# A change to a kernel

A Trainium2 kernel in raw Bass. Each change is traced through the code before it is run; then its result is given, and at the end why.

## The inputs

From the reference program:

~~~python
D_MODEL = 1024
BATCH = 1
SEQ = 256
DEPTH = 2
GRID_W = 64
CTX_LEN = 256
N_HEADS = 8
N_KV_HEADS = 2
HEAD_DIM = 128
Q_PER_KV = N_HEADS // N_KV_HEADS
ROPE_THETA = 10000.0
Q_BLOCK = 128
GLA_HEADS = 4
GLA_DK = D_MODEL // 2 // GLA_HEADS
GLA_DV = D_MODEL // GLA_HEADS
GLA_RANK = 16
GLA_TAU = 16.0
GLA_CHUNK = 64
CONV_CH = D_MODEL
CONV_WIDTH = 31
D_FF = -(-8 * D_MODEL // (3 * 256)) * 256
ALPHA = (2.0 * DEPTH) ** 0.25
BETA = (8.0 * DEPTH) ** -0.25
NORM_EPS = 1e-6
ATT_Q = N_HEADS * HEAD_DIM
ATT_KV = N_KV_HEADS * HEAD_DIM
GLA_K = GLA_HEADS * GLA_DK
GLA_V = GLA_HEADS * GLA_DV
N_BRANCH = 3
MEM_SPLITS = (ATT_KV, ATT_KV, GLA_K, GLA_V, 2 * GLA_RANK)
REST_SPLITS = (ATT_Q, GLA_K, GLA_V, 2 * CONV_CH, N_BRANCH * D_MODEL)
MEM_COLS = sum(MEM_SPLITS)
IN_COLS = MEM_COLS + sum(REST_SPLITS)
D_MIX = D_MODEL
N_MIXERS = 4
D_GROUP = D_MIX // N_MIXERS
MLA_HEADS = 4
MLA_Q_RANK = D_MODEL // 4
MLA_KV_RANK = D_MODEL // 8
MLA_NOPE = 64
MLA_ROPE = 32
CONV_WIDTH_2 = 3
def setup_inputs(seed=0):
    out = dict(first_inputs(seed))
    for name, value in second_inputs(seed + 1).items():
        if name != "x":
            out[name + "_2"] = value
    return out
def setup_inputs(seed=0):
    import zlib
    import numpy as np
    out = dict(_drawn_inputs(seed))
    spreads = {}
    factors = {'ctx': 4.276,
     'c_ctx': 3.286,
     'b_ada': 3.908,
     'q_norm': 38.585,
     'k_norm': 40.969,
     'gla_w_a2': 8.0,
     'gla_b_a': 5.518,
     'gla_norm': 58.639,
     'conv_b_dw': 8.0,
     'conv_ln_g': 35.425,
     'conv_ln_b': 30.262,
     'mla_q_norm_2': 3.652}
    for name, (base, spread) in spreads.items():
        noise = np.random.default_rng([zlib.crc32(name.encode()), seed]).standard_normal(out[name].shape)
        drawn = base * np.exp(spread * noise) if base else spread * noise
        out[name] = jnp.asarray(drawn.astype(out[name].dtype))
    for name, factor in factors.items():
        out[name] = (out[name] * factor).astype(out[name].dtype)
    return out
~~~

## The kernel

This version passes the check below. Parts that the changes do not touch are left out, as marked.

~~~python
import concourse.bass as bass
import numpy as np
from concourse import mybir
from concourse.alu_op_type import AluOpType as ALU
from contextlib import ExitStack
P = 128
D = 1024
KC = D // P
S = 256
QT = S // P
CTX, LAT = 0, 1
DEPTH = 2
EPS = 1e-6
ALPHA = (2.0 * DEPTH) ** 0.25
HEADS, KVH, DH = 8, 2, 128
GH, GDK, GDV, RANK, TAU = 4, 128, 256, 16, 16.0
TAPS = 31
PAD = TAPS // 2
FF = 2816
FC = FF // P
HALF = FC // 2
# ... lines 22 to 30 left out
TILES = 8
SLOTS = 3
ADA_COLS = 256
ADA_CHUNKS = ADA_COLS // P
ADA_GROUPS = 6 * D // ADA_COLS
ADA_LOADS = KC * ADA_CHUNKS // TILES
ADA_FIRST = 2 * D // ADA_COLS
PASS_LOADS = 16 + 2 + 8 + 2 + 8 + 4 + 4 + 3 * 16 + 8 + 8 + 3 * FC
USED = DEPTH * ADA_GROUPS * ADA_LOADS + 3 * PASS_LOADS + (2 + 2 + 8 + 4) + DEPTH * (16 + 8 + 3 * FC)
LOADS = -(-(USED + 2) // SLOTS) * SLOTS
VEC1 = {}
for _name, _n in (("b_ada", 48), ("q_norm", 1), ("k_norm", 1), ("gla_b_a", 8), ("gla_norm", 2), ("conv_b", 8),
                  ("conv_ln_g", 8), ("conv_ln_b", 8), ("ln1_g", 8), ("ln1_b", 8), ("ln2_g", 8), ("ln2_b", 8),
                  ("conv_w", 8 * TAPS)):
    VEC1[_name] = sum(n for _, n in VEC1.values()), _n
N_VEC1 = sum(n for _, n in VEC1.values())
# ... lines 47 to 61 left out
GLR = 32 + RANK
# ... lines 63 to 67 left out
    def up(self, name, k=1):
        self.of[name] = self.of.get(name, 0) + k
        return self.of[name]
    def at(self, name):
        return self.of.get(name, 0)
def spread(units, steps):
    return [[u for k, u in enumerate(units) if k * steps // len(units) == j] for j in range(steps)]
def attention_fill(l, s):
    units = [("qg", c) for c in range(GH)] + [("glr", 0)] + [("vg", c) for c in range(GH)]
# ... lines 77 to 79 left out
def gla_fill(l, s):
    units = [("cy", c) for c in range(KC)]
    if s == LAT:
        units += [("r", c) for c in range(KC)]
    if l == 0:
        groups = [(0, g) for g in range(16, ADA_GROUPS)] + [(1, g) for g in range(4)] if s == CTX else [(1, g) for g in range(14, ADA_GROUPS)]
        units += [("ada", g) for g in groups]
# ... lines 87 to 94 stand in the diff
    U8 = mybir.dt.uint8
    ACT = mybir.ActivationFunctionType
    AXX = mybir.AxisListType.X
    with ExitStack() as ctx:
# ... lines 99 to 106 left out
        h_hi = sb("h_hi", [P, KC, S], F32R)
        h_lo = sb("h_lo", [P, KC, S], F32R)
# ... lines 109 to 141 left out
        Q = view(arena1, 0, HEADS, S)
        K = view(arena1, 2048, KVH, 2 * S)
        V = view(arena1, 3072, 2 * QT, KVH * DH)
        state = view(arena1, 4096, 2, GH, GDV)
        KG = view(arena1, 6144, GH, S)
# ... lines 147 to 149 left out
        CV = view(arena2, KC * (S + 2 * PAD), KC, S)
        W = CV
# ... lines 152 to 154 left out
        glr = view(arena2, pt_at + 8 * S, S)
        assert pt_at + 9 * S <= 8192
        Z = view(arena2, 0, 2 * GH, S)
        DL = view(arena2, 0, 2, GH, S)
        B = view(arena2, 2048, 2 * GH, S)
        A = view(arena2, 4096, GH, QT, S)
# ... lines 161 to 163 left out
        osq = view(arena2, 0, KC, S)
        hsq = view(arena1, 7168, KVH + HEADS, S)
# ... lines 166 to 200 left out
        aux = [ctx.enter_context(nc.psum_tensor(f"aux{i}", [P, 512], F32)) for i in range(4)]
# ... lines 202 to 220 left out
        sems = {name: sem(name) for name in NAMES}
        block = ctx.enter_context(nc.Block())
        class Place:
            def __init__(self):
                self.n = Tally()
                self.tile = 0
                self.bank = 0
                self.split = 0
                self.turn = None
            def value(self, name, base):
                if self.turn is None or not PER_HALF.get(name):
                    return base
                return self.turn * PER_HALF[name] + base
            def up(self, name, k=1):
                return self.value(name, self.n.up(name, k))
            def now(self, name):
                return self.value(name, self.n.at(name))
# ... lines 238 to 245 left out
            def leave(self):
                self.turn = None
                for name, k in PER_HALF.items():
                    if self.n.at(name) != self.start.get(name, 0):
                        assert self.n.at(name) - self.start.get(name, 0) == k, (name, self.n.at(name) - self.start.get(name, 0), k)
                        self.n.up(name, k)
                self.split += self.split - self.first[1]
                self.tile += self.tile - self.first[0]
        PARAMS = 16 * 5
        @block.sync
        def _(sp):
            sp.dma_start(cvec[:, :, :], cvec_in).then_inc(sems["c_landed"], 16)
# ... lines 258 to 266 left out
            with sp.Fori(1, LOADS // SLOTS) as i:
                for s in range(SLOTS):
                    sp.wait_ge(sems["lo_ready"], i * SLOTS + (s + 1 - SLOTS))
# ... lines 270 to 275 left out
        def _(pool):
# ... lines 277 to 282 left out
        def _(pe):
            at = Place()
            n = at.n
            def weight(tiles=1):
                t = at.tile
                at.tile += tiles
                load, k = divmod(t, TILES)
                if k == 0:
                    pe.wait_ge(sems["lo_ready"], at.value("lo_ready", load + 1))
                cols = slice(k * P, (k + tiles) * P)
                return w_hi[:, load % SLOTS, cols], w_lo[:, load % SLOTS, cols], k == 0 and load > 0
            def used(mm, first):
                if first:
                    mm.then_inc(sems["w_used"], 1)
            def bank():
                c = n.up("lin_done")
                if c > 4:
                    pe.wait_ge(sems["lin_evac"], at.value("lin_evac", c - 4))
                return at.next_bank()
            def done(mm):
                mm.then_inc(sems["lin_done"], 1)
            def dense(hi, lo, ready=None, kcs=KC):
                o = bank()[:, 0:S]
                for k in range(kcs):
                    whi, wlo, first = weight()
                    if ready:
                        pe.wait_ge(sems[ready[0]], at.value(ready[0], ready[1] + k + 1))
                    used(pe.matmul(o, whi, hi[:, k, :], start=k == 0, stop=False), first)
# ... lines 311 to 316 stand in the diff
                    whi, wlo, first = weight(2)
                    for tt, o in enumerate(banks):
                        xhi, xlo = h_hi[:, k, tt * P:(tt + 1) * P], h_lo[:, k, tt * P:(tt + 1) * P]
# ... lines 320 to 326 left out
            def ada(group):
                o = bank()
                for k in range(KC):
                    whi, wlo, first = weight(ADA_CHUNKS)
# ... lines 331 to 336 left out
                pe.wait_ge(sems["lin_evac"], at.value("lin_evac", rows_moved))
                for c in range(ADA_CHUNKS):
                    mm = pe.matmul(o[:, 2 * c:2 * c + 2], mod_rows[:, b, c * P:(c + 1) * P], c1("pair")[0:4, :], start=True, stop=True)
# ... lines 340 to 346 stand in the diff
                elif kind == "vg":
                    token_major()
                elif kind == "glr":
                    o = bank()
                    for k in range(KC):
                        a = (l * KC + k) * GLR
                        pe.matmul(o[0:GLR, 0:S], wglr_hi[:, a:a + GLR], h_hi[:, k, :], start=k == 0, stop=False)
                        pe.matmul(o[0:GLR, 0:S], wglr_hi[:, a:a + GLR], h_lo[:, k, :], start=False, stop=False)
                        mm = pe.matmul(o[0:GLR, 0:S], wglr_lo[:, a:a + GLR], h_hi[:, k, :], start=False, stop=k == KC - 1)
                    done(mm)
                else:
                    ada(c)
# ... lines 359 to 365 left out
                        pe.wait_ge(sems["sq_ready"], at.up("sq_ready"))
# ... lines 367 to 437 left out
            def feed_forward(x):
                h0 = n.at("h_ready") - KC
                with pe.Fori(0, 2) as i:
# ... lines 441 to 448 stand in the diff
                        dense(s_hi, s_lo, ("s_ready", s0) if c == 0 else None, kcs=HALF)
                    n.up("r_ready", KC)
                    at.leave()
                for c in range(KC if x is not None else 0):
# ... lines 453 to 459 stand in the diff
                        d, h = divmod(2 * j + k, GH)
# ... lines 461 to 469 stand in the diff
                            unit(l, s, u)
                        pair = [aux[2 * (j % 2)], aux[2 * (j % 2) + 1]]
                        if j < STEPS - 1:
                            pe.wait_ge(sems["lev_ready"], at.up("lev_ready"))
                        if j >= 2:
                            pe.wait_ge(sems["a_copied"], at.value("a_copied", a0 + j - 1))
# ... lines 476 to 502 left out
                    pe.wait_ge(sems["lin_evac"], at.value("lin_evac", n.at("lin_done")))
# ... lines 504 to 526 left out
            for l in range(DEPTH):
                for s in (CTX, LAT):
                    full = l == 0 or s == LAT
                    x = X[:, :, s * S:(s + 1) * S]
                    ready = "h_ready", n.at("h_ready")
                    layernorm(x)
                    if l == 0 and s == CTX:
                        pe.wait_ge(sems["c_ready"], at.up("c_ready", 2))
                        for g in range(ADA_FIRST):
                            ada((0, g))
# ... lines 537 to 554 stand in the diff
                    for j in range(len(heads)):
                        if j >= 2:
                            pe.wait_ge(sems["qk_normed"], at.value("qk_normed", q0 + j - 1))
                        spread_row(aux[1 + j % 2][:, 0:S], heads[j][1]).then_inc(sems["spread_done"], 1)
                        if s == LAT and j >= 1:
                            rotate(heads, j - 1, q0, r0)
                    if s == LAT:
                        rotate(heads, len(heads) - 1, q0, r0)
                        n.up("qk_ready", len(heads))
                        pe.wait_ge(sems["qk_ready"], at.value("qk_ready", n.at("qk_ready")))
                    n.up("qk_normed", len(heads))
                    pe.wait_ge(sems["qk_normed"], at.value("qk_normed", n.at("qk_normed")))
                    if full:
# ... lines 568 to 580 left out
                        for c in range(KC):
                            dense(h_hi, h_lo)
                            dense(s_hi, s_lo)
                            if c == 3:
                                variance(osq)
# ... lines 586 to 594 stand in the diff
                        continue
                    pe.wait_ge(sems["sq_ready"], at.up("sq_ready"))
                    head_rows([("head256", c // 2, osq[:, c, :]) for c in range(KC)])
                    first = KC if s == CTX else 0
# ... lines 599 to 606 left out
                    ready = "s_ready", n.at("s_ready")
# ... lines 608 to 610 left out
                    ready = "h_ready", n.at("h_ready")
# ... lines 612 to 621 left out
            for l in range(DEPTH):
# ... lines 623 to 630 stand in the diff
                    if c == 3:
                        pe.wait_ge(sems["sq_ready"], at.up("sq_ready", 2))
# ... lines 633 to 661 left out
                pe.wait_ge(sems["lin_evac"], at.value("lin_evac", n.at("lin_done")))
# ... lines 663 to 684 left out
                pe.wait_ge(sems["sq_ready"], at.up("sq_ready", 4))
# ... lines 686 to 691 left out
                ready = "s_ready", n.at("s_ready")
# ... lines 693 to 701 left out
        def _(act):
            at = Place()
            n = at.n
            def split_to(load):
                while at.split < load:
                    m = at.split
                    at.split += 1
                    slot, turn = m % SLOTS, m // SLOTS
                    add = 16 * (turn + 1)
                    act.wait_ge(landed[slot], add if at.turn is None else at.turn * (16 * HALF) + add)
                    if m >= SLOTS:
                        act.wait_ge(sems["w_used"], at.value("w_used", m - SLOTS + 1))
                    act.activation(w_hi[:, slot, :], w_raw[:, slot, :], ACT.Copy).then_inc(sems["hi_ready"], 1)
            def arrived(tiles=KC):
                at.tile += tiles
                if tiles:
                    split_to((at.tile - 1) // TILES + 3)
                act.wait_ge(sems["lin_done"], at.up("lin_done"))
                n.up("lin_evac")
                return at.next_bank()
            def moved(ins):
                ins.then_inc(sems["lin_evac"], 1)
            def step(ins):
                ins.then_inc(sems["act_step"], 1)
                act.wait_ge(sems["act_step"], n.up("act_step"))
            def root(b, rows=P, slot=0):
# ... lines 728 to 735 stand in the diff
                    n.up("sq_ready")
            def high_parts(shift=None):
                for c in range(KC):
                    act.wait_ge(sems["t_ready"], at.up("t_ready"))
                    act.activation(h_hi[:, c, :], W[:, c, :], ACT.Identity if shift else ACT.Copy,
                                                   bias=shift(c) if shift else 0.0).then_inc(sems["hi_part"], 1)
# ... lines 742 to 794 left out
            def attention(items, scale, p_tile, pt_tile, high, fill, run):
# ... lines 796 to 814 left out
                def move_output(j):
                    groups, place, _, rows = items[j]
# ... lines 817 to 832 left out
            def ada(l, group):
# ... lines 834 to 836 left out
                moved(act.activation(mod_rows[:, b, :], o[0:4, 0:ADA_COLS], ACT.Copy))
                o = arrived(0)
# ... lines 839 to 845 stand in the diff
                elif kind == "vg":
                    for tt in range(QT):
                        o = arrived(0 if tt else 2 * KC)
                        moved(act.activation(VG[:, tt, 2 * P * c:2 * P * (c + 1)], o[:, 0:2 * P], ACT.Copy))
                elif kind == "cy":
                    o = arrived()
                    buffered(c, "m_ready") if c else n.up("m_ready", KC)
                    moved(act.activation(y_buf[:, c % 2, :], o[:, 0:S], ACT.Copy))
                elif kind == "r":
                    moved(act.activation(rbuf[:, c, :], arrived()[:, 0:S], ACT.Copy))
# ... lines 856 to 862 stand in the diff
                    o = arrived(0)
                    for k in range(2):
                        ins = act.activation(Z[:, 2 * j + k, :], o[:, k * S:(k + 1) * S], ACT.Identity,
                                             bias=v1(l, "gla_b_a", 2 * j + k))
                    moved(ins)
# ... lines 868 to 878 stand in the diff
                            act.activation(DL[:, j % 2], DL[:, j % 2], ACT.Exp, scale=1.0 / TAU).then_inc(sems["lev_exp"], 1)
# ... lines 880 to 883 left out
                src = DL if s == CTX else B[:, :, :].rearrange("p (d h) t -> p d h t", d=2)
                act.activation(DL[:, :, :, :], src[:, :, :, :], ACT.Exp, scale=1.0 / TAU).then_inc(sems["hat_exp"], 1)
# ... lines 886 to 895 left out
                if full:
                    act.wait_ge(sems["m_ready"], at.value("m_ready", n.at("m_ready")))
                    for h in range(GH):
                        o = arrived(0)
                        moved(act.activation(Q[:, 2 * h:2 * h + 2, :], o[:, :].rearrange("p (c t) -> p c t", c=2), ACT.Copy))
            act.wait_ge(sems["c_landed"], 16)
            step(act.activation(cvec[:, :, :], cvec[:, :, :], ACT.Silu))
            act.activation(c_hl[:, :, 0:2], cvec[:, :, :], ACT.Copy).then_inc(sems["c_ready"], 1)
            n.up("c_ready")
            split_to(2)
            def first_modulation():
                for g in range(ADA_FIRST):
                    ada(0, g)
                act.wait_ge(sems["params"], PARAMS)
                act.activation(wglr_hi[:, :], wglr[:, :], ACT.Copy).then_inc(sems["glr_split"], 1)
            for l in range(DEPTH):
                for s in (CTX, LAT):
                    full = l == 0 or s == LAT
                    x = X[:, :, s * S:(s + 1) * S]
                    modulated(l, s, 0, first_modulation if l == 0 and s == CTX else None)
                    if full:
                        n.up("y_ready", KC)
                        for c in range(KC):
                            o = arrived()
                            moved(act.activation(YP[:, c, PAD:PAD + S], o[:, 0:S], ACT.Copy))
# ... lines 921 to 943 stand in the diff
                        else:
                            items = [(1, s_hi[:, h, qt * P:(qt + 1) * P], None, (0, P)) for h in range(HEADS) for qt in range(QT)]
# ... lines 946 to 949 left out
                        for c in range(KC):
                            o = arrived()
                            buffered(c, "m_ready")
# ... lines 953 to 960 stand in the diff
                            act.wait_ge(sems["t_ready"], at.up("t_ready"))
                            act.activation(CV[:, c, :], CV[:, c, :], ACT.Silu, bias=v1(l, "conv_ln_b", c)).then_inc(sems["act_step"], 1)
                            n.up("act_step")
                        cv0 = n.at("act_step") - KC
                        for c in range(KC):
                            moved(act.activation(Q[:, c, :], arrived()[:, 0:S], ACT.Sigmoid))
                            act.wait_ge(sems["act_step"], cv0 + c + 1)
# ... lines 968 to 976 stand in the diff
                    act.wait_ge(sems["lin_evac"], n.at("lin_evac"))
                    act.activation(osq[:, :, :], Q[:, :, :], ACT.Square).then_inc(sems["sq_ready"], 1)
# ... lines 979 to 983 left out
                    act.wait_ge(sems["lin_evac"], n.at("lin_evac"))
# ... lines 985 to 1009 left out
            for l in range(DEPTH):
# ... lines 1011 to 1022 left out
                act.wait_ge(sems["lin_evac"], n.at("lin_evac"))
# ... lines 1024 to 1064 left out
                high_parts()
                feed_forward(None)
                act.wait_ge(sems["r_ready"], n.at("r_ready"))
            rms()
        @block.vector
        def _(dve):
            at = Place()
            n = at.n
            def step(ins):
                ins.then_inc(sems["dve_step"], 1)
                dve.wait_ge(sems["dve_step"], at.up("dve_step"))
            def over(t, k):
                return t.unsqueeze(1).broadcast_to([t.shape[0], k, t.shape[1]])
            def inverse(b, rows=P, slot=0, name="dve_step"):
                dve.wait_ge(sems["std_ready"], at.up("std_ready"))
# ... lines 1080 to 1088 stand in the diff
                dve.wait_ge(sems["mean_done"], at.up("mean_done"))
                for p in range(0, KC, 2):
                    dve.tensor_tensor(dst[:, p:p + 2, :], src[:, p:p + 2, :], over(aux[0][:, 0:S], 2), ALU.subtract).then_inc(sems["xc_ready"], 1)
                    n.up("xc_ready")
            def scale_chunk(src, g, c):
                dve.scalar_tensor_tensor(W[:, c, :], src[:, c, :], g(c), rstd[:, :], ALU.mult, ALU.mult).then_inc(sems["t_ready"], 1)
                n.up("t_ready")
            def low_part(c, shift):
                dve.wait_ge(sems["hi_part"], at.up("hi_part"))
                hi = h_hi[:, c, :].bitcast(F32)
                if shift:
                    dve.scalar_tensor_tensor(h_lo[:, c, :], W[:, c, :], shift(c), hi, ALU.add, ALU.subtract).then_inc(sems["h_ready"], 1)
                    n.up("h_ready")
                else:
                    dve.tensor_tensor(h_lo[:, c, :], W[:, c, :], hi, ALU.subtract).then_inc(sems["h_ready"], 1)
# ... lines 1104 to 1115 left out
                dve.wait_ge(sems["xc_ready"], at.now("xc_ready"))
# ... lines 1117 to 1120 left out
                dve.wait_ge(sems["xc_ready"], at.now("xc_ready"))
# ... lines 1122 to 1138 left out
                    dve.wait_ge(sems["lin_evac"], at.up("lin_evac"))
# ... lines 1140 to 1146 left out
                        dve.wait_ge(sems["lin_evac"], at.up("lin_evac", 2))
# ... lines 1148 to 1155 left out
            CONV_PIECES, PIECE = KC // 2 * PARTS, (TAPS - 1) // PARTS
# ... lines 1157 to 1175 left out
            def attention(items, scale, p_tile, high, fill, run):
                def top(j):
                    groups, bias, sink, qk_scale, _ = items[j]
                    dve.wait_ge(sems["s_done"], at.up("s_done"))
                    st = small[:, j % 2, :]
                    src = aux[j % 2][:, :]
                    if scale is None:
                        src = w2["scores"][:, j % 2, :]
                        step(dve.scalar_tensor_tensor(src, aux[j % 2][:, :], qk_scale, bias, ALU.mult, ALU.add))
                    step(dve.reduce_max(st[:, 0:groups], src.rearrange("p (g k) -> p g k", g=groups), AXX))
                    if sink is not None:
                        dve.tensor_scalar(st[:, 2:2 + groups], st[:, 0:groups], sink, -1.0, ALU.max, ALU.mult).then_inc(sems["nb_ready"], 1)
                        n.up("nb_ready")
                    else:
                        dve.tensor_scalar(st[:, 2:2 + groups], st[:, 0:groups], -1.0 if scale is None else -scale, None, ALU.mult).then_inc(sems["nb_ready"], 1)
                        n.up("nb_ready")
                def normalise(j):
                    groups, _, sink, _, _ = items[j]
# ... lines 1194 to 1199 left out
                    for g in range(groups):
                        p = p_tile[:, j % 2, g * w:(g + 1) * w]
                        ins = dve.tensor_scalar(p, p, st[:, 6 + g:7 + g], None, ALU.mult)
                    ins.then_inc(sems["pn_ready"], 1)
                    n.up("pn_ready")
                def low(j):
                    groups, _, _, _, (hi, lo) = items[j]
                    dve.wait_ge(sems["o_hi"], at.up("o_hi"))
# ... lines 1208 to 1216 stand in the diff
                        low(j - 2)
# ... lines 1218 to 1222 left out
            def modulation():
                for l, g, chunk in pending:
                    dve.wait_ge(sems["lin_evac"], chunk)
# ... lines 1226 to 1231 left out
            def unit(l, u, y0=None):
                kind, c = u
                if kind == "conv":
                    convolve(l, c, y0)
                elif kind == "cy":
                    dve.wait_ge(sems["lin_evac"], at.up("lin_evac"))
                    merge_chunk(c, Q[:, c, :])
                else:
                    n.up("lin_evac", 2 if kind in ("vg", "ada") else 1)
# ... lines 1241 to 1251 stand in the diff
                            src, dst = src[:, ::-1], dst[:, ::-1]
                        ins = dve.tensor_tensor_scan(dst, src, src, 0.0, ALU.add, ALU.bypass)
                step(ins)
                if full:
# ... lines 1256 to 1285 left out
                    def place(j):
                        pair = [aux[2 * (j % 2)], aux[2 * (j % 2) + 1]]
                        dve.wait_ge(sems["gram_done"], g0 + j + 1)
                        if j < 2:
                            kt, qs = (0, P) if j == 0 else (1, 0)
                            dve.tensor_copy(A[:, :, kt, qs:qs + P], pair[0][:, :].rearrange("p (h q) -> p h q", h=GH)).then_inc(sems["a_copied"], 1)
                            n.up("a_copied")
                            return
                        dve.wait_ge(sems["a_copied"], at.now("a_copied"))
                        for kt in range(QT):
                            ins = dve.copy_predicated(A[:, :, kt, kt * P:(kt + 1) * P], over(masks[:, j - 2, :], GH),
# ... lines 1297 to 1304 stand in the diff
                        if j < STEPS - 1:
# ... lines 1306 to 1316 stand in the diff
                        b = B[:, d * GH:(d + 1) * GH, :]
                        ins = dve.tensor_tensor(DL[:, d], b[:, :, a:a + 1].broadcast_to([P, GH, S]), b, ALU.subtract)
                    ins.then_inc(sems["hat_diff"], 1)
                    n.up("hat_diff")
                else:
                    dve.tensor_copy(small[:, 0, 15:16], B[:, 0, 0:1]).then_inc(sems["hat_diff"], 1)
# ... lines 1323 to 1325 left out
                for d in range(2):
                    ins = dve.tensor_tensor(DL[:, d], DL[:, d], t, ALU.mult)
                ins.then_inc(sems["hat_ready"], 1)
# ... lines 1329 to 1342 left out
            for l in range(DEPTH):
                for s in (CTX, LAT):
                    full = l == 0 or s == LAT
                    x = X[:, :, s * S:(s + 1) * S]
                    modulated(l, x, s, 0, 8, first_modulation if l == 0 and s == CTX else None)
                    if full:
# ... lines 1349 to 1351 left out
                        for c in range(KC):
                            dve.wait_ge(sems["lin_evac"], at.up("lin_evac", 2))
                            y = YP[:, c, PAD:PAD + S]
                            dve.tensor_tensor(y, y, gate_buf[:, c % 2, :], ALU.mult).then_inc(sems["y_ready"], 1)
                            n.up("y_ready")
# ... lines 1357 to 1366 stand in the diff
                    base = n.at("qk_normed")
                    def normed(j):
                        t, name = heads[j]
                        dve.wait_ge(sems["spread_done"], at.up("spread_done"))
                        dve.scalar_tensor_tensor(t, t, v1(l, name), aux[1 + j % 2][:, 0:S], ALU.mult, ALU.mult).then_inc(sems["qk_normed"], 1)
                        n.up("qk_normed")
                    def rotated(j):
                        t, _ = heads[j]
# ... lines 1375 to 1378 left out
                        dve.tensor_tensor(t, t, tmp[:, :], ALU.add).then_inc(sems["qk_ready"], 1)
                        n.up("qk_ready")
                        dve.wait_ge(sems["qk_ready"], at.now("qk_ready"))
                    for j in range(len(heads)):
                        normed(j)
                        if s == LAT and j >= 1:
# ... lines 1385 to 1391 stand in the diff
                        else:
                            items = [(1, None, None, None, (s_hi[:, h, qt * P:(qt + 1) * P], s_lo[:, h, qt * P:(qt + 1) * P]))
                                     for h in range(HEADS) for qt in range(QT)]
                        fill = spread(attention_fill(l, s), len(items))
                        pieces = spread([("conv", p) for p in range(piece, CONV_PIECES)], len(items))
                        attention(items, float(DH) ** -0.5, probs, True, [f + p for f, p in zip(fill, pieces)], lambda u: unit(l, u, y0))
                        dve.wait_ge(sems["dve_step"], at.now("dve_step"))
                        dve.tensor_copy(small[:, 0, 15:16], CV[:, 0, 0:1]).then_inc(sems["conv_done"], 1)
                        modulation()
                        centre(CV, CV)
                        for c in range(KC):
                            dve.wait_ge(sems["lin_evac"], at.up("lin_evac", 2))
                            merge_chunk(c, gate_buf[:, c % 2, :], first=True)
                            if c == 3:
                                inverse(aux[1])
                                dve.wait_ge(sems["xc_ready"], at.now("xc_ready"))
                                for k in range(KC):
                                    scale_chunk(CV, lambda k: v1(l, "conv_ln_g", k), k)
                        n.up("lin_evac", KC)
                        for c in range(KC):
# ... lines 1412 to 1419 stand in the diff
                    inverse(aux[0], ROWS, name="row_ready")
# ... lines 1421 to 1435 left out
                        dve.wait_ge(sems["lin_evac"], at.up("lin_evac"))
# ... lines 1437 to 1462 left out
                dve.wait_ge(sems["lin_evac"], at.up("lin_evac", 9))
# ... lines 1464 to 1476 left out
                dve.wait_ge(sems["lin_evac"], at.up("lin_evac", 4))
# ... lines 1478 to 1486 left out
                dve.wait_ge(sems["lin_evac"], at.up("lin_evac", 3 + 2 * MH + 2))
# ... lines 1488 to 1547 left out
        k, v, kg, vg, _, q, qg, r, ca, cg, g_att, g_gla, g_conv = np.split(
            w["w_in"], np.cumsum([256, 256, 512, 1024, 32, 1024, 512, 1024, 1024, 1024, 1024, 1024]), axis=1)
        chunks = {"qg": tiles(qg), "cy": tiles(w["w_conv_o"]), "r": tiles(r), "glr": np.zeros((1, 0, P, P), np.float32),
                  "vg": [token_tiles(vg[:, j * 2 * P:(j + 1) * 2 * P]) for j in range(GH)]}
        def unit(kind, c):
            return ada[c[0]][c[1]] if kind == "ada" else chunks[kind][c]
        for s in (CTX, LAT):
            if l == DEPTH - 1 and s == CTX:
                parts += [tiles(k), token_tiles(v), tiles(kg)] + chunks["vg"]
# ... lines 1557 to 1565 left out
    cq, ckv, kr, gb, gc, uc, up, qs, ks, vs = np.split(
        w["w_in"], np.cumsum([256, 128, 32, 256, 256, 256, 256, 256, 128]), axis=1)
# ... lines 1568 to 1634 left out
        glr = np.zeros((D, GLR), np.float32)
# ... lines 1636 to 1678 left out
~~~

## The check

Each version is built for the chip and then run in the instruction-level simulator with its race detector on. The run must end, and the outputs must be finite and agree with the reference within bounds. A version can fail by a data race, a semaphore race, a deadlock, NaN or inf, wrong values, a read of memory that it has not written, or a refusal by the build. The simulator fills memory that was never written with NaN and refuses most reads of bytes that still belong to an earlier tile.

## Change 1, to the kernel above

~~~diff
--- before.py
+++ after.py
@@ -87,8 +87,10 @@
     return units
 STEPS = 2 * len(LEVELS) + 1
 def gla_steps(l, s):
+    if l == DEPTH - 1 and s == CTX:
+        return [[("kg", 2), ("kg", 3)] + [("vg", c) for c in range(GH)]]
     units = gla_fill(l, s)
-    return [units[:3]] + spread(units[3:], STEPS)
+    return [units[:5]] + spread(units[5:], STEPS)
 def program(nc, stream, xt_in, cvec_in, vec1_in, vec2_in, glr_in, a2_in, const1_in, const2_in, small2_in, mask_in, out):
     F32 = mybir.dt.float32
     F32R = mybir.dt.float32r
@@ -311,6 +313,18 @@
                     pe.matmul(o, whi, lo[:, k, :], start=False, stop=False)
                     mm = pe.matmul(o, wlo, hi[:, k, :], start=False, stop=k == kcs - 1)
                 done(mm)
+            def dense_together(chunks, ready):
+                banks, tiles = [bank() for _ in range(chunks)], [[weight() for _ in range(KC)] for _ in range(chunks)]
+                for k in range(KC):
+                    pe.wait_ge(sems[ready[0]], at.value(ready[0], ready[1] + k + 1))
+                    for c, o in enumerate(banks):
+                        whi, wlo, _ = tiles[c][k]
+                        mm = pe.matmul(o[:, 0:S], whi, h_hi[:, k, :], start=k == 0, stop=False)
+                        used(mm, k == (KC - 1 if c else 0) and tiles[c][0][2])
+                        pe.matmul(o[:, 0:S], whi, h_lo[:, k, :], start=False, stop=False)
+                        mm = pe.matmul(o[:, 0:S], wlo, h_hi[:, k, :], start=False, stop=k == KC - 1)
+                        if k == KC - 1:
+                            done(mm)
             def token_major():
                 banks = [bank(), bank()]
                 for k in range(KC):
@@ -340,7 +354,7 @@
                 done(mm)
             def unit(l, s, u):
                 kind, c = u
-                if kind in ("qg", "r"):
+                if kind in ("qg", "kg", "r"):
                     dense(h_hi, h_lo)
                 elif kind == "cy":
                     dense(s_hi, s_lo, ("s_ready", n.at("s_ready") - KC))
@@ -441,8 +455,9 @@
                     at.enter(i)
                     pe.wait_ge(sems["lin_evac"], at.value("lin_evac", n.at("lin_done")))
                     at.bank = 0
-                    for c in range(2 * HALF):
-                        dense(h_hi, h_lo, ("h_ready", h0) if c == 0 else None)
+                    dense_together(3, ("h_ready", h0))
+                    for c in range(3, 2 * HALF):
+                        dense(h_hi, h_lo)
                     s0 = n.at("s_ready")
                     n.up("s_ready", HALF)
                     for c in range(KC):
@@ -453,7 +468,7 @@
                     pe.wait_ge(sems["r_ready"], n.at("r_ready") - KC + c + 1)
                     mean_chunk(x, c)
             def gla(l, s, full):
-                fill = gla_steps(l, s) if full else None
+                fill = gla_steps(l, s)
                 for j in range(4):
                     o = bank()
                     for k in range(2):
@@ -461,9 +476,9 @@
                         mm = pe.matmul(o[:, k * S:(k + 1) * S], wa2[32 * d:32 * d + RANK, l, h * GDK:(h + 1) * GDK],
                                        glr[32 * d:32 * d + RANK, :], start=True, stop=True)
                     done(mm)
+                for u in fill[0]:
+                    unit(l, s, u)
                 if full:
-                    for u in fill[0]:
-                        unit(l, s, u)
                     a0 = n.at("a_copied")
                     for j in range(STEPS):
                         for u in fill[j + 1]:
@@ -537,18 +552,20 @@
                         pe.wait_ge(sems["glr_split"], at.up("glr_split", 2))
                     n.up("h_ready", KC)
                     if full:
-                        for c in range(2 * KC):
-                            dense(h_hi, h_lo, ready if c == 0 else None)
-                    for c in range(KVH):
-                        dense(h_hi, h_lo, ready if c == 0 else None)
-                    if full:
-                        for c in range(HEADS):
+                        dense_together(3, ready)
+                        for c in range(3, 2 * KC):
                             dense(h_hi, h_lo)
+                        for c in range(KVH + HEADS):
+                            dense(h_hi, h_lo)
+                    else:
+                        dense_together(KVH, ready)
                     token_major()
+                    if not full:
+                        unit(l, s, ("glr", 0))
                     heads = [(K[:, c, s * S:(s + 1) * S], c) for c in range(KVH)] + [(Q[:, c, :], KVH + c) for c in range(HEADS) if full]
                     pe.wait_ge(sems["sq_ready"], at.up("sq_ready"))
                     head_rows([("head128", c, hsq[:, c, :]) for _, c in heads])
-                    for c in range(GH):
+                    for c in range(GH if full else 2):
                         dense(h_hi, h_lo)
                     pe.wait_ge(sems["row_ready"], at.up("row_ready"))
                     q0, r0 = n.at("qk_normed"), n.at("qk_ready")
@@ -586,9 +603,6 @@
                         for c in range(KC):
                             dense(h_hi, h_lo)
                         n.up("s_ready", KC)
-                    else:
-                        for u in [("glr", 0)] + [("vg", c) for c in range(GH)]:
-                            unit(l, s, u)
                     pe.wait_ge(sems["lin_evac"], at.value("lin_evac", n.at("lin_done")))
                     gla(l, s, full)
                     if not full:
@@ -623,8 +637,7 @@
                 variance(M)
                 ready = "h_ready", n.at("h_ready")
                 n.up("h_ready", KC)
-                for c in range(3):
-                    dense(h_hi, h_lo, ready if c == 0 else None)
+                dense_together(3, ready)
                 dense(h_hi, h_lo)
                 for c in range(12):
                     dense(h_hi, h_lo)
@@ -728,8 +741,8 @@
                 act.wait_ge(sems["var_done"], at.up("var_done"))
                 act.activation(std[0:rows, slot, :], b[0:rows, 0:S], ACT.Sqrt, bias=EPS).then_inc(sems["std_ready"], 1)
                 n.up("std_ready")
-            def squares(src, dst, ready=None):
-                for p in range(0, KC, 2):
+            def squares(src, dst, ready=None, pieces=range(0, KC, 2)):
+                for p in pieces:
                     if ready:
                         act.wait_ge(sems[ready], at.up(ready))
                     act.activation(dst[:, p:p + 2, :], src[:, p:p + 2, :], ACT.Square).then_inc(sems["sq_ready"], 1)
@@ -839,7 +852,9 @@
                 moved(act.activation(mod[:, l, ADA_CHUNKS * group:ADA_CHUNKS * (group + 1), :], o[:, 0:2 * ADA_CHUNKS].rearrange("p (c s) -> p c s", s=2), ACT.Copy))
             def unit(l, u):
                 kind, c = u
-                if kind == "qg":
+                if kind == "kg":
+                    moved(act.activation(KG[:, c, :], arrived()[:, 0:S], ACT.Copy))
+                elif kind == "qg":
                     moved(act.activation(QG[:, c, :], arrived()[:, 0:S], ACT.Copy, scale=float(GDK) ** -0.5))
                 elif kind == "glr":
                     moved(act.activation(glr[0:GLR, :], arrived(0)[0:GLR, 0:S], ACT.Copy))
@@ -856,7 +871,7 @@
                 else:
                     ada(*c)
             def gla(l, s, full):
-                fill = gla_steps(l, s) if full else None
+                fill = gla_steps(l, s)
                 if full:
                     act.wait_ge(sems["s_ready"], at.value("s_ready", n.at("s_ready")))
                 for j in range(4):
@@ -868,11 +883,12 @@
                 act.wait_ge(sems["lin_evac"], n.at("lin_evac"))
                 step(act.activation(B[:, :, :], Z[:, :, :], ACT.Abs))
                 step(act.activation(B[:, :, :], B[:, :, :], ACT.Exp, scale=-1.0))
-                act.activation(B[:, :, :], B[:, :, :], ACT.Ln, bias=1.0).then_inc(sems["ln_ready"], 1)
-                n.up("ln_ready")
+                for d in range(2):
+                    act.activation(B[:, d * GH:(d + 1) * GH, :], B[:, d * GH:(d + 1) * GH, :], ACT.Ln, bias=1.0).then_inc(sems["ln_ready"], 1)
+                n.up("ln_ready", 2)
+                for u in fill[0]:
+                    unit(l, u)
                 if full:
-                    for u in fill[0]:
-                        unit(l, u)
                     for j in range(STEPS):
                         if j < STEPS - 1:
                             act.wait_ge(sems["diff_ready"], at.up("diff_ready"))
@@ -921,23 +937,25 @@
                             o = arrived()
                             buffered(c, "y_ready")
                             moved(act.activation(gate_buf[:, c % 2, :], o[:, 0:S], ACT.Sigmoid))
-                    for c in range(KVH):
-                        moved(act.activation(K[:, c, s * S:(s + 1) * S], arrived()[:, 0:S], ACT.Copy))
-                    if full:
-                        for c in range(HEADS):
-                            moved(act.activation(Q[:, c, :], arrived()[:, 0:S], ACT.Copy))
+                    heads = [K[:, c, s * S:(s + 1) * S] for c in range(KVH)] + [Q[:, c, :] for c in range(HEADS) if full]
+                    for c, t in enumerate(heads):
+                        if full:
+                            o = arrived()
+                        else:
+                            o = arrived(KC * KVH if c == 0 else 0)
+                        moved(act.activation(t, o[:, 0:S], ACT.Copy))
+                        act.wait_ge(sems["lin_evac"], at.now("lin_evac"))
+                        ins = act.activation(hsq[:, c, :], t, ACT.Square)
+                    ins.then_inc(sems["sq_ready"], 1)
+                    n.up("sq_ready")
                     for tt in range(QT):
                         o = arrived(0 if tt else 2 * KC)
                         moved(act.activation(V[:, s * QT + tt, :], o[:, 0:KVH * DH], ACT.Copy))
-                    act.wait_ge(sems["lin_evac"], n.at("lin_evac"))
-                    ins = act.activation(hsq[:, 0:KVH, :], K[:, :, s * S:(s + 1) * S], ACT.Square)
-                    if full:
-                        ins = act.activation(hsq[:, KVH:, :], Q[:, :, :], ACT.Square)
-                    ins.then_inc(sems["sq_ready"], 1)
-                    n.up("sq_ready")
+                    if not full:
+                        unit(l, ("glr", 0))
                     root(aux[0], ROWS)
-                    for c in range(GH):
-                        moved(act.activation(KG[:, c, :], arrived()[:, 0:S], ACT.Copy))
+                    for c in range(GH if full else 2):
+                        unit(l, ("kg", c))
                     if full:
                         if s == CTX:
                             items = [(QT, s_hi[:, h, :], None, (0, P)) for h in range(HEADS)]
@@ -953,8 +971,8 @@
                             moved(act.activation(gate_buf[:, c % 2, :], o[:, 0:S], ACT.Sigmoid))
                             o = arrived()
                             moved(act.activation(y_buf[:, c % 2, :], o[:, 0:S], ACT.Copy))
-                            if c == 0:
-                                squares(CV, osq, "xc_ready")
+                            if c < 2:
+                                squares(CV, osq, "xc_ready", range(4 * c, 4 * c + 4, 2))
                             if c == 3:
                                 root(aux[1])
                         for c in range(KC):
@@ -968,9 +986,6 @@
                             act.activation(s_hi[:, c, :], CV[:, c, :], ACT.Copy).then_inc(sems["cv32_ready"], 1)
                             n.up("cv32_ready")
                         n.up("s_ready", KC)
-                    else:
-                        for u in [("glr", 0)] + [("vg", c) for c in range(GH)]:
-                            unit(l, u)
                     gla(l, s, full)
                     if not full:
                         continue
@@ -1080,9 +1095,8 @@
                 r, t, v = rstd[0:rows, :], tmp[0:rows, :], b[0:rows, 0:S]
                 step(dve.reciprocal(r, std[0:rows, slot, :]))
                 step(dve.scalar_tensor_tensor(t, v, EPS, r, ALU.add, ALU.mult))
-                step(dve.tensor_tensor(t, t, r, ALU.mult))
-                step(dve.tensor_scalar(t, t, -0.5, 1.5, ALU.mult, ALU.add))
-                dve.tensor_tensor(r, r, t, ALU.mult).then_inc(sems[name], 1)
+                step(dve.scalar_tensor_tensor(t, t, -0.5, r, ALU.mult, ALU.mult))
+                dve.scalar_tensor_tensor(r, t, 1.5, r, ALU.add, ALU.mult).then_inc(sems[name], 1)
                 n.up(name)
                 dve.wait_ge(sems[name], at.now(name))
             def centre(src, dst):
@@ -1208,9 +1222,9 @@
                     dve.tensor_tensor(lo, aux[3][:, 0:groups * P], hi.bitcast(F32), ALU.subtract).then_inc(sems["o_ready"], 1)
                     n.up("o_ready")
                 for j in range(len(items)):
+                    top(j)
                     if j >= 1:
                         normalise(j - 1)
-                    top(j)
                     for u in fill[j]:
                         run(u)
                     if high and j >= 2:
@@ -1241,11 +1255,12 @@
                     if kind == "ada":
                         pending.append((c[0], c[1], n.at("lin_evac")))
             def gla(l, s, full):
-                fill = gla_steps(l, s) if full else None
+                fill = gla_steps(l, s)
                 dve.wait_ge(sems["lin_evac"], at.up("lin_evac", 4))
-                dve.wait_ge(sems["ln_ready"], at.up("ln_ready"))
-                step(dve.scalar_tensor_tensor(Z[:, :, :], Z[:, :, :], 0.0, B[:, :, :], ALU.min, ALU.subtract))
                 for d in range(2):
+                    dve.wait_ge(sems["ln_ready"], at.up("ln_ready"))
+                    zd = Z[:, d * GH:(d + 1) * GH, :]
+                    step(dve.scalar_tensor_tensor(zd, zd, 0.0, B[:, d * GH:(d + 1) * GH, :], ALU.min, ALU.subtract))
                     for h in range(GH):
                         src, dst = Z[:, d * GH + h, :], B[:, d * GH + h, :]
                         if d == 1:
@@ -1297,8 +1312,6 @@
                                                       pair[kt][:, :].rearrange("p (h q) -> p h q", h=GH))
                         ins.then_inc(sems["a_copied"], 1)
                         n.up("a_copied")
-                    for u in fill[0]:
-                        unit(l, u)
                     for j in range(STEPS):
                         if j >= 1:
                             decay(j - 1)
@@ -1306,11 +1319,16 @@
                             differences(j)
                         if j >= 2:
                             place(j - 2)
-                        for u in fill[j + 1]:
+                        for u in fill[j]:
                             unit(l, u)
+                    for u in fill[STEPS]:
+                        unit(l, u)
                     place(STEPS - 2)
                     place(STEPS - 1)
                     n.up("gram_done", STEPS)
+                else:
+                    for u in fill[0]:
+                        unit(l, u)
                 if s == CTX:
                     for d in range(2):
                         a = S - 1 if d == 0 else 0
@@ -1357,10 +1375,10 @@
                             for _ in range(1 + c % 2 if c else 0):
                                 convolve(l, piece, y0)
                                 piece += 1
-                        for _ in range(6):
+                        for _ in range(3):
                             convolve(l, piece, y0)
                             piece += 1
-                    n.up("lin_evac", KVH + (HEADS if full else 0) + QT)
+                    n.up("lin_evac", KVH + QT + (HEADS if full else 1))
                     inverse(aux[0], ROWS, name="row_ready")
                     heads = [(K[:, c, s * S:(s + 1) * S], "k_norm") for c in range(KVH)]
                     heads += [(Q[:, c, :], "q_norm") for c in range(HEADS) if full]
@@ -1385,7 +1403,7 @@
                             rotated(j - 1)
                     if s == LAT:
                         rotated(len(heads) - 1)
-                    n.up("lin_evac", GH)
+                    n.up("lin_evac", GH if full else 2)
                     if full:
                         if s == CTX:
                             items = [(QT, None, None, None, (s_hi[:, h, :], s_lo[:, h, :])) for h in range(HEADS)]
@@ -1412,8 +1430,6 @@
                             dve.wait_ge(sems["cv32_ready"], at.up("cv32_ready"))
                             dve.tensor_tensor(s_lo[:, c, :], CV[:, c, :], s_hi[:, c, :].bitcast(F32), ALU.subtract).then_inc(sems["s_ready"], 1)
                             n.up("s_ready")
-                    else:
-                        n.up("lin_evac", 1 + 2 * GH)
                     gla(l, s, full)
                     if not full:
                         continue
~~~

### Trace

1. The hunks in order.
- `gla_steps`: the last layer's CTX pass gets one list (kg 2, kg 3, four vg). Other passes prefill five units instead of three.
- PE `dense_together`: new. It touches several banks, several weight loads, `lo_ready`, `w_used`, `h_ready`, `lin_done`.
- PE `unit`: adds "kg".
- PE `feed_forward`: the first three chunks go through `dense_together(3, ...)`.
- PE `gla`: `fill[0]` runs for both kinds of pass.
- PE main loop: `dense_together(3, ready)` when full, `dense_together(KVH, ready)` otherwise. glr moves up, and only two kg chunks run when not full.
- PE second mixer: `dense_together(3, ready)`.
- ACT: `squares` takes pieces, `unit` gains kg, Ln is split in two, `hsq` squares are taken per head, `squares(CV, osq, ...)` is spread over c = 0, 1, and glr/vg move.
- DVE: a shorter Newton step, `top(j)` before `normalise(j - 1)`, Z and B handled per direction, units shifted by a step, and new `lin_evac` counts.

2. The weight ring decides whether `dense_together` can start. `SLOTS = 3`, `TILES = 8`. PE `weight()` does, for every tile with k == 0, `pe.wait_ge(sems["lo_ready"], at.value("lo_ready", load + 1))`, and returns `k == 0 and load > 0`. `used(mm, first)` increments `w_used` on a matmul. One count is therefore given per load from load 1 on. In `dense`, the first matmul of load n brings `w_used` to n, which says that loads 0 to n - 1 have been read.

3. On ACT, `split_to` has, for load m, `act.wait_ge(sems["w_used"], at.value("w_used", m - SLOTS + 1))` and only then writes `w_hi[:, slot, :]` with `hi_ready`. For m = 3 the wait is 1: the first matmul of load 1, so slot 0 is free. For a general m the wait is m - 2, which is met by the first matmul of load m - 2.

4. Run the first call by hand. In layer 0, CTX, PE does `for g in range(ADA_FIRST): ada((0, g))`. `ADA_FIRST` = 2048 / 256 = 8, `ADA_CHUNKS` = 2, and each group takes 8 × `weight(2)` = 16 tiles = 2 loads. Eight groups use tiles 0 to 127, loads 0 to 15. The next tile is 128: load 16, k = 0. Those loads yield first flags for loads 1 to 15, so at most `w_used` = 15. The matmul lines inside `ada` are left out, but `weight` supplies exactly 15 flags there.

5. Then `dense_together(3, ready)`. Its first line builds `banks`, then `tiles` as `[[weight() for _ in range(KC)] for _ in range(chunks)]`. KC = 8, so each chunk is one whole load: 16, 17, 18. The three waits queued on PE are `lo_ready` >= 17, >= 18 and >= 19. All three stand before the first `pe.matmul` of the call, because the comprehension finishes before `for k in range(KC)` begins.

6. Could `bank()` stop it earlier? It waits for `lin_evac` of four products back. The three new products take three of four places, and the older products are evacuated by ACT without any of these matmuls. That closes on `if c > 4` with c - 4 always before this group.

7. Does load 18 become ready? Its slot is 18 % 3 = 0, last held by load 15. ACT's wait for m = 18 is `w_used` >= 18 - 3 + 1 = 16. Count 16 is the flag of load 16. In `dense_together` it is carried by c = 0, k = 0: `used(mm, k == (KC - 1 if c else 0) and tiles[c][0][2])`. That matmul lies behind the PE wait `lo_ready` >= 19.

8. Could ACT have split load 18 earlier by some other route? `arrived` calls `split_to((at.tile - 1) // TILES + 3)`. After the last `ada`, tile = 128, so the target is 127 // 8 + 3 = 18, which covers loads up to 17. Load 17 needs `w_used` >= 15, which the first matmul of load 15 gives. The next `arrived()`, for the first YP chunk, has tile = 136, so 135 // 8 + 3 = 19, and includes m = 18. ACT stops at `w_used` >= 16. Any other call of `split_to` would hold the same wait, since the wait depends on m alone.

9. Could `lo_ready` reach 19 without ACT? The writer of `w_lo` is in lines left out. The printed sync loop waits for `lo_ready` of an earlier load before it refills the raw slot, and the low part of load 18 needs the high part that ACT has not written. A count of 19 before that would mean publishing weights never split. Nothing printed increments it early.

10. The cycle is PE (needs `lo_ready` 19) → split of load 18 → ACT (needs `w_used` 16) → first matmul of load 16 → PE. Is it dependent on timing? No: the counts 19 and 16 are fixed, and the Trainium skill describes each engine as having its own instruction stream that synchronizes only through semaphores. A wait ahead in PE's stream holds the later matmul. The earlier `dense` escaped because it asked for load 16 only, then 17 after using 16.

11. Is two chunks different? `dense_together(KVH, ready)` with loads a and a + 1 needs the split of a + 1, hence `w_used` >= a - 1, the flag of the load before. That one can proceed. So three chunks is exactly one too many. The `feed_forward` and second mixer calls use three as well, and the same arithmetic applies to them when they start a load.

12. The release flags inside `dense_together`: c = 1 flags at k = 7, after c = 0 has issued its k = 7 matmuls, and the Trainium skill says matmuls complete in program order. Load 16 is then fully read. c = 2 flags at k = 7 after c = 1's three matmuls, so load 17 is read. These releases are sound but come too late for the entry waits.

13. Accumulation: three groups are open at once, each in its own bank through `at.next_bank()`, so one group's `start` does not clear another's bits. This closes on separate entries of `banks`.

14. Remaining places, briefly. DVE `inverse`: with v = var, t = (v + EPS)·r, then t = -0.5·t·r, then r = (t + 1.5)·r, equal to the old formula. `ln_ready` goes up twice on ACT and is awaited once per d on DVE. Non-full DVE counts: `KVH + QT + 1` covers k, v and glr; then 2 for kg; then `fill[0]` gives 2 for kg and 8 for vg: consistent with `n.up("lin_evac", 2 if kind in ("vg", "ada") else 1)`. ACT's `hsq` squares wait for the evacuation through `at.now("lin_evac")`. With `top(j)` ahead of `normalise(j - 1)`, `small` is indexed by j % 2, so the two halves do not meet.

15. Weighing: the later hunks show no fault in the printed lines. The entry of the first `dense_together(3, ready)` forms a certain cycle on every schedule, in layer 0's first pass, before any later change is reached. The forecast is a deadlock: PE held at `lo_ready` >= 19 and ACT held at `w_used` >= 16.

Verdict before the run: it deadlocks (chance of passing: 4 in 100).

### Result

The version deadlocked.

~~~text
DeadlockException: Deadlock detected!
simulate(): machine quiescent with 12 timeline(s) still parked — deadlock:
  Core 0: PL waits for ACT, ACT waits for PE, PE waits for PL.
  The program has branches, so an instruction said to be still to come may never run.
  Core 0: PL is stuck at I-113 (TensorTensor, kernel.py:282): hi_ready (Sem103) is 18 and must be >= 19. ACT I-19323 (Activation, kernel.py:727) would add 1, but ACT is stuck at it; 632 more instructions would add to it.
  Core 0: ACT is stuck at I-19323 (Activation, kernel.py:727): w_used (Sem105) is 15 and must be >= 16. PE I-336 (Matmult, kernel.py:322) would add 1, but comes 1 instruction after I-335, where PE is stuck; 632 more instructions would add to it.
  Core 0: PE is stuck at I-335 (EventSemaphore, just before kernel.py:322): lo_ready (Sem104) is 18 and must be >= 19. PL I-1
~~~

## Trying a fix

Step 10 holds: PE lacks `lo_ready` 19, PL lacks `hi_ready` 19, ACT lacks `w_used` 16; the message is cut inside PL's entry. Each load's wait must stand at its first use, behind c = 0's flag. Mending `dense_together` covers every three-chunk caller.

~~~diff
--- before.py
+++ after.py
@@ -315,8 +315,10 @@
                 done(mm)
             def dense_together(chunks, ready):
-                banks, tiles = [bank() for _ in range(chunks)], [[weight() for _ in range(KC)] for _ in range(chunks)]
+                banks, tiles = [bank() for _ in range(chunks)], []
                 for k in range(KC):
                     pe.wait_ge(sems[ready[0]], at.value(ready[0], ready[1] + k + 1))
                     for c, o in enumerate(banks):
+                        if k == 0:
+                            tiles.append([weight() for _ in range(KC)])
                         whi, wlo, _ = tiles[c][k]
                         mm = pe.matmul(o[:, 0:S], whi, h_hi[:, k, :], start=k == 0, stop=False)
~~~

The matmul of load 16 now raises `w_used` to 16 before PE waits for `lo_ready` 19, so ACT can split load 18 on its first `arrived`. Counts and tile order stay unchanged, and the k = 7 flags still follow the last reads of the load before. The risk is a second fault in the later hunks, such as `top` ahead of `normalise` or the earlier `hsq` writes, whose partners are partly left out; the printed counts agree. Chance of passing: 87 in 100.

The patched version passed the check.

The run confirms that the patch cures the deadlock: all three-chunk calls stay, with no wait beyond those the fetch already had, each moved to its chunk's first matmul. Nothing of the change is given up. The try asked too much in saying that each load's wait must stand behind c = 0's flag: only the third load's wait must, while the first stands ahead of that flag in the patch too and the second could. The message is cut inside PE's entry, where it starts to name a PL instruction; PL's own entry is whole. The later hunks passed together, not each alone, so none is proven by itself. The patched version was not run on a chip. The printed code shows no other place that fetches whole loads before its first matmul.

## Why change 1 failed

The rule comes from the code: a wait ahead of a matmul must not need a count which that matmul gives. Before the change, `dense` called `weight()` just before each tile's matmuls, so every load was asked for only after the first matmul of the load before it had been issued. A chip would hang too, since the Trainium skill's page on debugging hangs lists unsatisfiable semaphore waits as a cause.

The trace in hindsight. The trace reached the real cause; steps 5, 7 and 10 decided it and hold. Step 15's "before any later change is reached" is too strong: layer norm stands ahead of the stall, and it most likely runs the shortened `inverse`, though its calling lines are left out.

Step 4 relied on the left-out matmuls of `ada`, and step 9 on the left-out low-part writer; the message settles both, the latter as a Pool TensorTensor stuck on `hi_ready`. Step 11's extension to `feed_forward` and the second mixer was not run with the early fetch, because the first call stopped the program. Most of the later hunks lay behind the stall. Step 14 named no second fault among them, and the patched version, which keeps them all, passed.

To carry over. When a change fetches several weight loads before the first matmul, compare the split wait of the last load, `m - SLOTS + 1`, with the `w_used` count already given at that point. If the missing count comes from a matmul behind the fetch, the ring deadlocks.
